# A change to a kernel

A Trainium2 kernel in raw Bass. Each change is traced through the code before it is run; then its result is given, and at the end why.

## The inputs

From the reference program:

~~~python
D_MODEL = 1024
BATCH = 1
SEQ = 512
DEPTH = 1
CHUNK = 64
MIX_WIDTH = D_MODEL
ATTN_WIDTH = MIX_WIDTH // 2
ATTN_HEAD_DIM = 64
ATTN_HEADS = ATTN_WIDTH // ATTN_HEAD_DIM
ATTN_KV_HEADS = max(1, ATTN_HEADS // 4)
ATTN_GROUP = ATTN_HEADS // ATTN_KV_HEADS
WINDOW = 128
WIN_CHUNKS = WINDOW // CHUNK
DN_WIDTH = MIX_WIDTH - ATTN_WIDTH
DN_HEAD_DIM = 128
DN_HEADS = DN_WIDTH // DN_HEAD_DIM
DN_CONV_WIDTH = 4
N_EXPERTS = 32
TOP_K = 4
D_FF = D_MODEL
SWIGLU_LIMIT = 7.0
SWIGLU_ALPHA = 1.702
MOE_BLOCK = 128
NORM_EPS = 1e-6
IN_SIZES = (ATTN_HEADS * ATTN_HEAD_DIM, ATTN_KV_HEADS * ATTN_HEAD_DIM, ATTN_KV_HEADS * ATTN_HEAD_DIM,
            DN_WIDTH, DN_WIDTH, DN_WIDTH, DN_WIDTH, DN_HEADS, DN_HEADS)
IN_WIDTH = sum(IN_SIZES)
IN_SPLITS = tuple(int(s) for s in np.cumsum(IN_SIZES)[:-1])
kernel_name = "hybrid_swa_sink_gdn_moe_block"
_drawn_inputs = setup_inputs
def setup_inputs(seed: int = 0) -> dict:
    key = jax.random.key(seed)
    ks = jax.random.split(key, 18)
    f32 = jnp.float32
    L = DEPTH
    nrm = lambda k, s: jax.random.normal(k, s, f32)
    x = nrm(ks[0], (BATCH, SEQ, D_MODEL))
    norm_mix_w = 1.0 + 0.02 * nrm(ks[1], (L, D_MODEL))
    w_in = nrm(ks[2], (L, D_MODEL, IN_WIDTH)) * D_MODEL ** -0.5
    attn_q_norm_w = 1.0 + 0.02 * nrm(ks[3], (L, ATTN_HEAD_DIM))
    attn_k_norm_w = 1.0 + 0.02 * nrm(ks[4], (L, ATTN_HEAD_DIM))
    attn_sinks = 0.5 * nrm(ks[5], (L, ATTN_HEADS))
    dn_conv_w = nrm(ks[6], (L, DN_CONV_WIDTH, 3 * DN_WIDTH)) * DN_CONV_WIDTH ** -0.5
    dn_a_log = jnp.log(jax.random.uniform(ks[7], (L, DN_HEADS), f32, 1.0, 16.0))
    dt = jnp.exp(jax.random.uniform(ks[8], (L, DN_HEADS), f32, math.log(1e-3), math.log(1e-1)))
    dn_dt_bias = dt + jnp.log(-jnp.expm1(-dt))
    dn_out_norm_w = 1.0 + 0.02 * nrm(ks[9], (L, DN_HEAD_DIM))
    w_out = nrm(ks[10], (L, MIX_WIDTH, D_MODEL)) * MIX_WIDTH ** -0.5
    norm_ffn_w = 1.0 + 0.02 * nrm(ks[11], (L, D_MODEL))
    router_w = nrm(ks[12], (L, D_MODEL, N_EXPERTS)) * D_MODEL ** -0.5
    router_b = 0.01 * nrm(ks[13], (L, N_EXPERTS))
    expert_w_gate_up = nrm(ks[14], (L, N_EXPERTS, D_MODEL, 2 * D_FF)) * D_MODEL ** -0.5
    expert_b_gate_up = 0.01 * nrm(ks[15], (L, N_EXPERTS, 2 * D_FF))
    expert_w_down = nrm(ks[16], (L, N_EXPERTS, D_FF, D_MODEL)) * D_FF ** -0.5
    expert_b_down = 0.01 * nrm(ks[17], (L, N_EXPERTS, D_MODEL))
    return {"x": x, "norm_mix_w": norm_mix_w, "w_in": w_in, "attn_q_norm_w": attn_q_norm_w,
            "attn_k_norm_w": attn_k_norm_w, "attn_sinks": attn_sinks, "dn_conv_w": dn_conv_w,
            "dn_a_log": dn_a_log, "dn_dt_bias": dn_dt_bias, "dn_out_norm_w": dn_out_norm_w,
            "w_out": w_out, "norm_ffn_w": norm_ffn_w, "router_w": router_w, "router_b": router_b,
            "expert_w_gate_up": expert_w_gate_up, "expert_b_gate_up": expert_b_gate_up,
            "expert_w_down": expert_w_down, "expert_b_down": expert_b_down}
def setup_inputs(seed=0):
    import zlib
    import numpy as np
    out = dict(_drawn_inputs(seed))
    spreads = {}
    factors = {'attn_q_norm_w': 5.147,
     'attn_k_norm_w': 6.252,
     'attn_sinks': 8.0,
     'expert_b_gate_up': 8.0,
     'expert_b_down': 8.0,
     'dn_out_norm_w': 2.697,
     'router_b': 3.101}
    for name, (base, spread) in spreads.items():
        noise = np.random.default_rng([zlib.crc32(name.encode()), seed]).standard_normal(out[name].shape)
        drawn = base * np.exp(spread * noise) if base else spread * noise
        out[name] = __import__('jax').numpy.asarray(drawn.astype(out[name].dtype))
    for name, factor in factors.items():
        out[name] = (out[name] * factor).astype(out[name].dtype)
    return out
~~~

## The kernel

This version passes the check below. Parts that the changes do not touch are left out, as marked.

~~~python
from contextlib import ExitStack
import numpy as np
import concourse.bass as bass
from concourse import mybir
from concourse.alu_op_type import AluOpType as ALU
ACT = mybir.ActivationFunctionType
AX = mybir.AxisListType
F32 = mybir.dt.float32
I32 = mybir.dt.int32
U32 = mybir.dt.uint32
P = 128
D = 1024
S = 512
NT = S // P
# ... lines 15 to 19 left out
HD = 4
NE, TOPK = 32, 4
EPS = 1e-6
BT = 32
MAXB = S * TOPK // BT + NE
QW = 256
ROWS = S * 4
PAD_ROW = ROWS
NC = QW // 32
# ... lines 29 to 36 left out
def hybrid_block(nc, x, norm_mix_w, w_in, qn_w, kn_w, sinks, conv_w, a_log, dt_bias, out_norm_w, w_out,
                 norm_ffn_w, router_w, router_b, w_gu, b_gu, w_dn, b_dn, out):
    ctx = ExitStack()
    with ctx:
# ... lines 41 to 43 left out
        def S_(name):
            if name not in sems:
                sems[name] = ctx.enter_context(nc.semaphore(name))
            return sems[name]
# ... lines 48 to 53 left out
        ident = sb("ident", P)
        XG = sb("XG", QW)
        XT = sb("XT", 2 * P)
        GU = sb("GU", 2 * QW)
        SIG = sb("SIG", QW)
        AT = sb("AT", 2 * P)
# ... lines 60 to 65 left out
        LASTB = sb("LASTB", NE + 1, I32)
        GATE = sb("GATE", 4 * TOPK)
# ... lines 68 to 76 left out
        GV, SPT, SPM = small(184, 16), small(200, 16), small(216, 16)
# ... lines 78 to 99 left out
        ONES = W0[:, 21504:21632]
# ... lines 101 to 107 left out
        DZ = W1[:, 6144:8192].rearrange("p (t n) -> p t n", t=NT)
# ... lines 109 to 134 left out
        ZNW = W0[:, 23856:23984]
# ... lines 136 to 138 left out
        HN = [W1[:, 4096 + D * t:4096 + D * t + D] for t in range(NT)]
# ... lines 140 to 147 left out
        RT = W0[:, 20480:22272]
        OH = RT[:, 0:512].rearrange("p (t k e) -> p t k e", t=NT, k=TOPK)
        MASK = RT[:, 512:640].rearrange("p (t e) -> p t e", t=NT)
        IO32 = RT[:, 640:672]
        IOB = RT[:, 800:800 + MAXB + 1]
        ONE32 = RT[:, 900:932]
        STRU = RT[:, 932:1060]
        ONER = RT[:, 1060:1188]
        TOKM = RT[:, 1188:1192]
        PJ, PM4 = RT[:, 1192:1193], RT[:, 1193:1194]
        PJI, PMI = RT[:, 1194:1195].bitcast(I32), RT[:, 1195:1196].bitcast(I32)
        LPAD = RT[:, 1428:1428 + MAXB + 1]
        RK, TPOS, BLK = [RT[:, 1196 + 16 * i:1212 + 16 * i] for i in range(3)]
# ... lines 161 to 166 stand in the diff
        LISTS = W1[:, 20480:24576]
        OHB = LISTS[:, 0:512].rearrange("p (t k e) -> p t k e", t=NT, k=TOPK)
        B1 = LISTS[:, 0:NT * TOPK * (MAXB + 1)].rearrange("p (t k b) -> p t k b", t=NT, k=TOPK)
        EQ, T1, TG = [LISTS[:, 1552 + 512 * i:2064 + 512 * i].rearrange("p (t k m) -> p t k m", t=NT, k=TOPK) for i in range(3)]
        L4, G4 = [LISTS[0:MAXB + 1, 3088 + P * i:3216 + P * i] for i in range(2)]
        GATEB = ident[:, 0:MAXB + 1]
        XGV = XG[:, :].rearrange("p (f c) -> p c f", c=NC)
        XTV = XT[:, :].rearrange("p (c f) -> p c f", c=NC)
        ACTV = GU[:, 0:QW].rearrange("p (f c) -> p c f", c=NC)
        ATV = AT[:, :].rearrange("p (c f) -> p c f", c=NC)
        PS = [ctx.enter_context(nc.psum_tensor(f"PS{i}", [P, 512], F32))[:, :] for i in range(4)]
        PSC = ctx.enter_context(nc.psum_tensor("PSC", [P, 2, 512], F32))
        PS += [PSC[:, 0, :], PSC[:, 1, :]]
        PS += [ctx.enter_context(nc.psum_tensor(f"PS{i}", [P, 512], F32))[:, :] for i in (6, 7)]
        PA = PS[0:2]
        TA, TB, AO, XP = PS[2], PS[3], PS[6], PS[7]
# ... lines 183 to 188 stand in the diff
            a = v.shape[1]
            return v.rearrange("p (a o) -> p a o", o=1).to_broadcast([P, a, n])
        def bm(v, a):
            return v.rearrange("p (o n) -> p o n", o=1).to_broadcast([v.shape[0], a, v.shape[1]])
        def h4(v):
            return v.rearrange("p (h n) -> p h n", h=HD)
# ... lines 195 to 205 left out
        def _(sp):
            def biases(e, p):
                sp.dma_start(BGU[p][0:P:32, :].rearrange("p (g n) -> p g n", g=2),
                             b_gu[e].rearrange("(g j n) -> j g n", g=2, j=4)).then_inc(S_(f"bias_in{p}"), 16)
                sp.dma_start(BDN[p][0:P:32, :], b_dn[e].rearrange("(j n) -> j n", j=4)).then_inc(S_(f"bias_in{p}"), 16)
# ... lines 211 to 216 left out
            def dn_part(e, p, parts, through=None):
                for q in parts:
                    if through is not None:
                        sp.wait_ge(S_("dn_read"), through) if q == 0 else sp.wait_ge(S_("d_ps"), through + 1)
                    sp.dma_start(DNW[p][:, 4 * q:4 * q + 4, :],
                                 w_dn[e].rearrange("(p k) n -> p k n", p=P)[:, 4 * q:4 * q + 4, :]).then_inc(S_(f"dn_in{p}{q}"), 16)
            def small_parameters():
# ... lines 224 to 231 left out
                sp.dma_start(ZNW, rep(out_norm_w)).then_inc(S_("par_in"), 16)
# ... lines 233 to 275 left out
                sp.dma_start(TS[at, :, :, at].rearrange("r c h j -> r (c h) j"),
                             inv_d[at, :].rearrange("s (r j) -> r s j", r=16)).then_inc(S_("sys_moved"), 16)
# ... lines 278 to 284 stand in the diff
            sp.wait_ge(S_("uw_ps"), 2 * NT)
            gu_part(0, 0, [0])
# ... lines 287 to 297 left out
            sp.wait_ge(S_("hn_ready"), NT)
            sp.wait_ge(S_("h_out"), 16 * NT)
# ... lines 300 to 311 stand in the diff
                gu_part(e, p, range(4), through)
                dn_part(e, p, range(2), through)
                sp.wait_ge(S_("y_free"), e - 1)
                biases(e, p)
            with sp.Fori(1, NE // 2) as r:
                reload(2 * r, 0)
                reload(2 * r + 1, 1)
            nb = sp.value_load(LASTB[0:1, NE - 1:NE], min_val=NE - 1, max_val=MAXB - 1) + 1
            sp.wait_ge(S_("scattered"), nb * 16)
            sp.sem_inc(S_("passed"), 1)
        @block.gpsimd
# ... lines 323 to 340 stand in the diff
            g.memset(odd, 1.0).then_inc(S_("p_b"), 1)
            g.wait_ge(S_("p_b"), 2)
            g.affine_select(out=odd, in_=odd, compare_op=ALU.is_ge, fill=0.0, base=0,
                            pattern=[[-32, 4], [0, 16]], channel_multiplier=1).then_inc(S_("p_b"), 1)
            g.wait_ge(S_("p_b"), 3)
            g.affine_select(out=odd, in_=odd, compare_op=ALU.is_ge, fill=0.0, base=15,
                            pattern=[[32, 4], [0, 16]], channel_multiplier=-1).then_inc(S_("p_b"), 1)
            def q_decayed(c):
                g.wait_ge(S_("eg_row"), c + 1)
                g.tensor_tensor(h4(B[c]["QET"]), h4(B[c]["QET"]), QT[:, :, c * P:(c + 1) * P], ALU.mult).then_inc(S_("qet"), 1)
            def corner_masked(c):
                g.wait_ge(S_("li"), 2 * c + 2)
                g.tensor_tensor(h4(B[c]["CT"]), h4(B[c]["LT"]), bm(MSK, HD), ALU.mult).then_inc(S_("ct"), 1)
# ... lines 354 to 370 left out
            g.iota(PJI, pattern=[[0, 1]], base=0, channel_multiplier=1).then_inc(S_("consts"), 1)
            g.iota(TOKM, pattern=[[512, 4]], base=-ROWS, channel_multiplier=4, allow_small_or_imprecise_dtypes=True).then_inc(S_("consts"), 1)
            g.iota(IO32, pattern=[[1, 32]], base=0, channel_multiplier=0, allow_small_or_imprecise_dtypes=True).then_inc(S_("consts"), 1)
            g.iota(IOB, pattern=[[1, MAXB + 1]], base=0, channel_multiplier=0, allow_small_or_imprecise_dtypes=True).then_inc(S_("consts"), 1)
# ... lines 375 to 378 left out
            g.affine_select(out=STRU, in_=STRU, compare_op=ALU.is_gt, fill=0.0, base=0,
                            pattern=[[1, P]], channel_multiplier=-1).then_inc(S_("consts"), 1)
            def normed_out(t):
                g.wait_ge(S_("hn_ready"), t + 1)
                g.dma_start(hn_d[t * 512:(t + 1) * 512, :].rearrange("(p j) n -> p (j n)", j=4), HN[t]).then_inc(S_("hn_out"), 16)
# ... lines 384 to 386 left out
            g.wait_ge(S_("mask"), 2)
            g.tensor_tensor(MSUM[:, 0, :], MASK[:, 0, :], MASK[:, 1, :], ALU.add).then_inc(S_("msum"), 1)
            normed_out(3)
# ... lines 390 to 409 stand in the diff
                if not (isinstance(i, int) and i == 0):
                    g.wait_ge(S_("scattered"), i * 16)
                g.tensor_copy(IDXS[:, :], IDX[:, bass.ds(at, 1)]).then_inc(S_("idx_scat"), 1)
                g.wait_ge(S_("idx_scat"), i + 1)
                g.wait_ge(S_("ys_ready"), i + 1)
                g.sem_inc(S_("passed"), 1)
# ... lines 416 to 424 stand in the diff
            scatter(0)
            with g.Fori(1, ahead + 1) as i:
                next_gather(i + 3)
                scatter(i)
            scatter(ahead + 1)
            scatter(ahead + 2)
        @block.scalar
        def _(a):
            def ut_copies(t):
                for half in range(2):
                    n = 2 * t + half
                    a.wait_ge(S_("ut_ps"), n + 1)
                    a.activation(UT[:, 4 * half:4 * half + 4, t * P:(t + 1) * P], h4(PS[2 + half]), ACT.Copy).then_inc(S_("ut_ready"), 1)
            def tok_unit(n):
# ... lines 439 to 444 left out
                a.activation(dst, PA[n % 2][:, 0:256], ACT.Copy).then_inc(S_("tok_evac"), 1)
# ... lines 446 to 465 left out
            for t in range(NT):
                if t >= 2:
                    a.wait_ge(S_("z_done"), t - 1)
                a.activation(SGZ[t % 2], DZ[:, t, 0:512], ACT.Sigmoid).then_inc(S_("z_sig"), 1)
# ... lines 470 to 577 left out
            for m in range(len(LEVELS) * NT):
# ... lines 579 to 582 left out
                elif lv == 1:
                    a.activation(p1[:, 0:HD * 32], bank[:, 0:HD * 32], ACT.Copy).then_inc(S_("p1_ready"), 1)
                else:
                    a.activation(p1[64:P, :], bank[64:P, 0:HD * 64], ACT.Copy).then_inc(S_("p1_ready"), 1)
            a.wait_ge(S_("q_scale"), 2)
            a.activation(SCQ, SCQ2, ACT.Sqrt).then_inc(S_("q_root"), 1)
            def uw_copies(c):
                a.wait_ge(S_("uw_ps"), 2 * c + 1)
                a.activation(B[c]["USOL"], PS[2], ACT.Copy).then_inc(S_("uw"), 1)
                a.wait_ge(S_("uw_ps"), 2 * c + 2)
                a.activation(B[c]["WT"], PS[3], ACT.Copy).then_inc(S_("uw"), 1)
            def dcat_copy(c):
                a.wait_ge(S_("dcat_ps"), c + 1)
                a.activation(CAT[:, 4:8, c * P:(c + 1) * P], h4(PS[2 + c % 2]), ACT.Copy).then_inc(S_("dcat"), 1)
            def o_copy(c):
                a.wait_ge(S_("o_ps"), c + 1)
                a.activation(OB[:, c, :], PS[6 - 2 * (c % 2)], ACT.Copy).then_inc(S_("o_evac"), 1)
# ... lines 600 to 621 left out
            for t in range(NT):
                a.wait_ge(S_("h_add"), 2 * t + 2)
                a.activation(HN[t], H[t], ACT.Square, accum_out=SSH[:, t:t + 1]).then_inc(S_("ssh"), 1)
                a.wait_ge(S_("meansq"), 2 * NT + 3 + t)
                a.activation(RSH[:, t:t + 1], SSH[:, t:t + 1], ACT.Sqrt).then_inc(S_("sqrt"), 1)
                for half in range(2):
                    a.wait_ge(S_("ht_ps"), 2 * t + half + 1)
                    if t >= 2:
                        a.wait_ge(S_("lg_ps"), t - 1)
                    a.activation(HNT[t % 2][:, 4 * half:4 * half + 4, :], h4(PS[2 + half]), ACT.Copy).then_inc(S_("ht_ready"), 1)
# ... lines 632 to 638 stand in the diff
                a.wait_ge(S_("gate_ready"), i + 1)
                if not (isinstance(i, int) and i == 0):
                    a.wait_ge(S_("act_ready"), i)
                if not isinstance(i, int):
                    a.wait_ge(S_("ys_ready"), i - 1)
                a.activation(SIG[:, :], GU[:, 0:QW], ACT.Sigmoid, scale=ALPHA).then_inc(S_("sig_ready"), 1)
            def y_scale(i):
# ... lines 646 to 649 left out
                a.activation(Y[:, :], SIG[:, :], ACT.Copy, scale=GATEB[:, bass.ds(at, 1)]).then_inc(S_("ys_ready"), 1)
# ... lines 651 to 656 left out
            y_scale(last)
        @block.tensor
# ... lines 659 to 665 stand in the diff
                    n = 2 * t + half
                    if n >= 2:
                        pe.wait_ge(S_("ut_ready"), n - 1)
                    for j in range(4):
                        k = 4 * half + j
                        last = pe.transpose(PS[2 + half][:, j * P:(j + 1) * P], X[:, t, k * P:(k + 1) * P], ident[:, :])
# ... lines 672 to 705 left out
            pe.transpose(XP[:, 0:48], CWR, ident[0:48, 0:48]).then_inc(S_("cw_ps"), 1)
# ... lines 707 to 768 left out
            for i in range(CHU + 2):
# ... lines 770 to 772 left out
                if 2 <= i < NCH + 2:
# ... lines 774 to 781 left out
                    for kv in range(KV):
                        last = mm(AO[64 * kv:64 * kv + 64, 0:256], v[:, 64 * kv:64 * kv + 64], PT[0:k, 256 * kv:256 * kv + 256], True, True)
                    last.then_inc(S_("pv_ps"), 1)
                if i in (1, 2):
                    if i == 2:
                        pe.wait_ge(S_("pt_ready"), 1)
# ... lines 788 to 798 stand in the diff
                    for kv in range(KV):
                        rows = slice(64 * kv, 64 * kv + 64)
                        for hp in range(2):
                            last = mm(PSC[:, kv, hp * P:hp * P + k1 - k0],
# ... lines 803 to 858 left out
            for m in range(STEPS + 1):
                if m < STEPS:
# ... lines 861 to 865 left out
                    else:
                        pe.wait_ge(S_("t_upd"), m - NT + 1)
                        for h in range(HD):
                            for at, to, s in corners(lv):
                                last = pe.matmul(bank[to:to + s, h * s:h * s + s], b["LT"][at:at + s, h * P + to:h * P + to + s],
                                                 b["T"][at:at + s, h * P + at:h * P + at + s], start=True, stop=True,
                                                 tile_position=(at, to), skip_group_check=True)
                    last.then_inc(S_("p1_ps"), 1)
                if m >= 1:
# ... lines 875 to 889 left out
                    elif lv == 1:
                        for h in range(HD):
                            for at, to, s in corners(lv):
                                last = pe.matmul(bank[to:to + s, h * s:h * s + s], b["U"][to:to + s, h * P + to:h * P + to + s],
                                                 b["P1"][to:to + s, h * s:h * s + s], start=True, stop=True,
                                                 tile_position=(to, to), skip_group_check=True)
                    else:
                        for h in range(HD):
                            last = pe.matmul(bank[0:64, h * 64:h * 64 + 64], b["P1"][64:P, h * 64:h * 64 + 64],
                                             b["U"][64:P, h * P + 64:h * P + P], start=True, stop=True,
                                             tile_position=(64, 0), skip_group_check=True)
# ... lines 901 to 978 left out
            def logits(t):
# ... lines 980 to 984 left out
                last.then_inc(S_("lg_ps"), 1)
# ... lines 986 to 1007 left out
            def fill(count):
                for _ in range(count):
                    pe.transpose(PS[1][:, 0:P], ident[:, :], ident[:, :])
# ... lines 1011 to 1017 left out
            mm(COUNT, ONER, MSUM[:, 1, :], True, False)
            mm(RANKS[:, 0, :], STRU, MASK[:, 0, :], True, True)
            mm(RANKS[:, 1, :], ONER, MASK[:, 0, :], True, False)
            mm(RANKS[:, 1, :], STRU, MASK[:, 1, :], False, True)
            mm(RANKS[:, 2, :], ONER, MSUM[:, 0, :], True, False)
            mm(RANKS[:, 2, :], STRU, MASK[:, 2, :], False, True)
            mm(RANKS[:, 3, :], ONER, MSUM[:, 1, :], True, False)
# ... lines 1025 to 1048 stand in the diff
                    pe.wait_ge(S_("gu_evac"), i)
                for k in range(KD):
                    if first_of_expert and k % 2 == 0:
                        pe.wait_ge(S_(f"gu_in{p}{k // 2}"), rnd)
                    for j in range(4):
                        rhs = GUW[p][:, k, :].rearrange("p (g n) -> p g n", g=2)[:, :, j * QW:(j + 1) * QW]
                        last = pe.matmul(GPS[32 * j:32 * j + 32, :].rearrange("p (g n) -> p g n", g=2),
                                         XT[:, 32 * k:32 * k + 32], rhs,
# ... lines 1057 to 1062 stand in the diff
                if rnd is not None:
                    pe.wait_ge(S_(f"dn_in{p}0"), rnd)
                    pe.wait_ge(S_(f"dn_in{p}1"), rnd)
                for k in range(KD):
                    for j in range(4):
                        last = pe.matmul(DPS[32 * j:32 * j + 32, :],
                                         AT[:, 32 * k:32 * k + 32],
# ... lines 1070 to 1073 left out
                last.then_inc(S_("d_ps"), 1)
# ... lines 1075 to 1081 left out
            def expert(e, p, before, rnd, prnd):
                gate_up(before + 1, p, rnd, True, False)
# ... lines 1084 to 1089 stand in the diff
                down(0, 0, 16)
            with pe.If(last > 1):
# ... lines 1092 to 1094 left out
            with pe.Fori(0, NE // 2 - 1) as r:
# ... lines 1096 to 1102 left out
        def _(v):
            stt, tt, ts = v.scalar_tensor_tensor, v.tensor_tensor, v.tensor_scalar
            chain = [0]
            def link(ins):
                chain[0] += 1
                ins.then_inc(S_("v_chain"), 1)
                v.wait_ge(S_("v_chain"), chain[0])
            v.wait_ge(S_("nw_in"), 16)
            for t in range(NT):
                r = RSX[:, t:t + 1]
                v.wait_ge(S_("ssx"), t + 1)
                ts(SSX[:, t:t + 1], SSX[:, t:t + 1], 1.0 / D, EPS, ALU.mult, ALU.add).then_inc(S_("meansq"), 1)
                v.wait_ge(S_("sqrt"), t + 1)
                link(v.reciprocal(r, r))
                stt(out=X[:, t, :], in0=X[:, t, :], scalar=RSX[:, t:t + 1], in1=NW, op0=ALU.mult, op1=ALU.mult).then_inc(S_("u_ready"), 1)
# ... lines 1118 to 1123 left out
            ts(SSA, SSA, 1.0 / DH, EPS, ALU.mult, ALU.add).then_inc(S_("meansq"), 1)
            v.wait_ge(S_("sqrt"), NT + 1)
            link(v.reciprocal(RNA, RNA))
            def qk_normed(t):
# ... lines 1128 to 1130 left out
                tt(q[:, 0:512].rearrange("p (h g d) -> p g h d", h=4, g=2),
                   AQ[:, t, 0:512].rearrange("p (g h d) -> p g h d", g=2, h=4),
                   RNA[:, 10 * t:10 * t + 8].rearrange("p (g h o) -> p g h o", g=2, o=1).to_broadcast([P, 2, 4, 64]), ALU.mult).then_inc(S_("qkn"), 1)
                k = q[:, 512:640].rearrange("p (g d) -> p g d", g=2)
                tt(k, AQ[:, t, 512:640].rearrange("p (g d) -> p g d", g=2), bc(RNA[:, 10 * t + 8:10 * t + 10], 64), ALU.mult).then_inc(S_("qkn"), 1)
                v.wait_ge(S_("qkn"), 3 * t + 2)
                tt(k, k, bm(KWT, 2), ALU.mult).then_inc(S_("qkn"), 1)
            qk_normed(0)
            qk_normed(1)
            for t in range(NT):
                v.wait_ge(S_("z_sig"), t + 1)
# ... lines 1142 to 1148 stand in the diff
            v.wait_ge(S_("dn_vec"), 1)
            link(ts(SPT, SPT, 0.0, None, ALU.max))
            v.wait_ge(S_("dn_act"), 2)
            ts(SPM, SPM, 1.0, None, ALU.add).then_inc(S_("dn_vec"), 1)
            v.wait_ge(S_("dn_act"), 4)
            link(tt(SPT, SPT, SPM, ALU.add))
            v.wait_ge(S_("dn_act"), 3)
            link(ts(AL, AL, -1.0, None, ALU.mult))
            tt(GV.rearrange("p (t h) -> p t h", t=NT), SPT.rearrange("p (t h) -> p t h", t=NT), bm(AL, NT), ALU.mult).then_inc(S_("dn_vec"), 1)
            v.wait_ge(S_("cw_ps"), 1)
# ... lines 1159 to 1162 left out
            def taps(i):
# ... lines 1164 to 1170 left out
                ts(cv, src, CW[:, 36 + tile:37 + tile], None, ALU.mult).then_inc(S_("conv"), 1)
                for j in range(1, 4):
                    v.wait_ge(S_("conv"), 4 * i + j)
                    col = (3 - j) * 12 + tile
                    stt(out=cv[:, j:S], in0=src[:, 0:S - j], scalar=CW[:, col:col + 1], in1=cv[:, j:S],
                        op0=ALU.mult, op1=ALU.add).then_inc(S_("conv"), 1)
# ... lines 1177 to 1185 left out
            def softmax_a(n):
# ... lines 1187 to 1197 left out
                tt(pb, sc, MXS.rearrange("p (k h o) -> p k h o", k=2, o=1).to_broadcast([P, 2, 2, w]), ALU.subtract).then_inc(S_("shifted"), 1)
            def softmax_b(n):
# ... lines 1200 to 1208 left out
                tt(pb, pb, bc(RDEN, w), ALU.mult).then_inc(S_("pnorm"), 1)
            def keys(c):
                tt(h4(B[c]["KA"]), KTM[:, c, :, :], bc(RSK[:, 4 * c:4 * c + 4], P), ALU.mult).then_inc(S_("ka_ready"), 1)
            def differences(c):
                v.wait_ge(S_("grow_ps"), c + 1)
                tt(h4(B[c]["DEC"]), h4(TB), bm(NEGM, HD), ALU.add).then_inc(S_("dsub"), 1)
# ... lines 1215 to 1222 left out
            def att_add(n):
# ... lines 1224 to 1228 left out
                tt(hh, hh, PS[half], ALU.add).then_inc(S_("h_att"), 1)
            for i in range(CHU + 2):
# ... lines 1231 to 1234 left out
                if 1 <= i <= CHU:
                    silu(i - 1)
# ... lines 1237 to 1243 stand in the diff
                    v.wait_ge(S_("dn_vec"), 4)
                    tt(EGD, GLC, GC, ALU.subtract).then_inc(S_("dn_vec"), 1)
                if i == 6:
                    for c in range(NT):
                        v.wait_ge(S_("sq_done"), c + 1)
                        v.tensor_reduce(SSK[:, 4 * c:4 * c + 4], h4(SQK[c]), AX.X, ALU.add).then_inc(S_("ssq"), 1)
                    v.wait_ge(S_("ssq"), NT)
                    v.wait_ge(S_("dn_act"), 1)
                    ts(SSK, SSK, EPS, None, ALU.add).then_inc(S_("meansq"), 1)
                if i == 7:
# ... lines 1254 to 1260 stand in the diff
                    keys(2)
                    keys(3)
                if GROW <= i < GROW + NT:
                    differences(i - GROW)
                if i == 9:
                    v.wait_ge(S_("qss_ps"), HD)
                    ts(SCQ2, XP[:, 0:16], EPS, None, ALU.add).then_inc(S_("q_scale"), 1)
                    v.wait_ge(S_("q_scale"), 1)
                    link(v.reciprocal(SCQ2, SCQ2))
                    ts(SCQ2, SCQ2, 1.0 / P, None, ALU.mult).then_inc(S_("q_scale"), 1)
# ... lines 1271 to 1298 left out
            for m in range(len(LEVELS) * NT):
# ... lines 1300 to 1305 left out
                elif lv == 1:
# ... lines 1307 to 1314 left out
                    for at, to in ((0, 32), (64, 96)):
                        ins = v.transpose(h4(b["U"])[at:at + 32, :, to:to + 32], h4(b["T"])[to:to + 32, :, at:at + 32])
                    ins.then_inc(S_("u_upd"), 1)
                else:
# ... lines 1319 to 1325 stand in the diff
                v.wait_ge(S_("state"), c)
                link(tt(h4(new), h4(old), bc(EGL[:, 4 * c:4 * c + 4], P), ALU.mult))
            def state_added(c):
                new = STATES[(c + 1) % 2]
                v.wait_ge(S_("kv_ps"), c + 1)
                if c:
                    tt(new, new, PS[5], ALU.add).then_inc(S_("state"), 1)
# ... lines 1333 to 1338 left out
            def out_squares(c):
                v.wait_ge(S_("sq_done"), NT + c + 1)
                v.tensor_reduce(SSO[:, 4 * c:4 * c + 4], h4(B[c]["VN"]), AX.X, ALU.add).then_inc(S_("ssq"), 1)
                v.wait_ge(S_("ssq"), NT + c + 1)
                link(tt(SSO[:, 4 * c:4 * c + 4], SSO[:, 4 * c:4 * c + 4], SCQ2[:, 4 * c:4 * c + 4], ALU.mult))
                ts(SSO[:, 4 * c:4 * c + 4], SSO[:, 4 * c:4 * c + 4], 1.0 / P, EPS, ALU.mult, ALU.add).then_inc(S_("meansq"), 1)
            def out_normed(c):
# ... lines 1346 to 1351 left out
                tt(OB[:, c, :], OB[:, c, :], DZ[:, c, 0:512], ALU.mult).then_inc(S_("dn_out"), 1)
# ... lines 1353 to 1371 left out
            tt(RW, RW, bc(FWT, NE), ALU.mult).then_inc(S_("rw_scaled"), 1)
            def top4(t):
                v.wait_ge(S_("lg_ps"), t + 1)
                stt(out=LG[:, t, :], in0=LGP[t % 2], scalar=RSH[:, t:t + 1], in1=RB, op0=ALU.mult, op1=ALU.add).then_inc(S_("logits"), 1)
# ... lines 1376 to 1379 left out
                ts(GATE[:, 4 * t:4 * t + 4], MX8[:, t, 0:4], MX8[:, t, 0:1], None, ALU.subtract).then_inc(S_("v_gate"), 1)
                v.wait_ge(S_("consts"), 8)
                link(tt(OH[:, t], bm(IO32, TOPK), bc(MIF[:, t, 0:TOPK], NE), ALU.is_equal))
                v.tensor_reduce(MASK[:, t, :], OH[:, t].rearrange("p k e -> p e k"), AX.X, ALU.add).then_inc(S_("mask"), 1)
            def normed(t):
                stt(out=HN[t], in0=H[t], scalar=RSH[:, t:t + 1], in1=FW, op0=ALU.mult, op1=ALU.mult).then_inc(S_("hn_ready"), 1)
            for t in range(NT):
                for half in range(2):
                    v.wait_ge(S_("outproj"), 2 * t + half + 1)
                    hh = H[t][:, half * 512:half * 512 + 512]
                    tt(hh, hh, PS[half], ALU.add).then_inc(S_("h_add"), 1)
# ... lines 1391 to 1400 left out
                ts(SSH[:, t:t + 1], SSH[:, t:t + 1], 1.0 / D, EPS, ALU.mult, ALU.add).then_inc(S_("meansq"), 1)
                v.wait_ge(S_("sqrt"), 2 * NT + 3 + t)
                link(v.reciprocal(RSH[:, t:t + 1], RSH[:, t:t + 1]))
                normed(t)
# ... lines 1405 to 1416 stand in the diff
            link(v.tensor_reduce(RK.rearrange("p (t k) -> p t k", t=NT), OHB, AX.X, ALU.add))
# ... lines 1418 to 1425 stand in the diff
                    TPOS.rearrange("p (t k m) -> p t k m", t=NT, m=1).to_broadcast([P, NT, TOPK, BT]), ALU.is_equal))
# ... lines 1427 to 1453 stand in the diff
                    v.wait_ge(S_("at_ready"), i)
                tt(GU[:, :], GPS, BGU[p][:, :], ALU.add).then_inc(S_("gu_evac"), 1)
                v.wait_ge(S_("gu_evac"), i + 1)
                ts(GU[:, 0:QW], GU[:, 0:QW], LIMIT, None, ALU.min).then_inc(S_("gate_ready"), 1)
                x_turn(i + 1)
                ts(GU[:, QW:2 * QW], GU[:, QW:2 * QW], LIMIT, -LIMIT, ALU.min, ALU.max)
                v.wait_ge(S_("sig_ready"), i + 1)
                tt(SIG[:, :], SIG[:, :], GU[:, 0:QW], ALU.mult).then_inc(S_("glu"), 1)
                v.wait_ge(S_("glu"), i + 1)
                stt(out=GU[:, 0:QW], in0=GU[:, QW:2 * QW], scalar=1.0, in1=SIG[:, :], op0=ALU.add, op1=ALU.mult).then_inc(S_("act_ready"), 1)
                v.wait_ge(S_("act_ready"), i + 1)
                v.wait_ge(S_("d_ps"), i + 1)
# ... lines 1466 to 1472 left out
            def y_evac(i, p):
                v.wait_ge(S_("d_ps"), i + 2)
                tt(SIG[:, :], DPS, BDN[p][:, :], ALU.add).then_inc(S_("y_ready"), 1)
# ... lines 1476 to 1523 left out
~~~

## The check

Each version is built for the chip and then run in the instruction-level simulator with its race detector on. The run must end, and the outputs must be finite and agree with the reference within bounds. A version can fail by a data race, a semaphore race, a deadlock, NaN or inf, wrong values, a read of memory that it has not written, or a refusal by the build. The simulator fills memory that was never written with NaN and refuses most reads of bytes that still belong to an earlier tile. The race detector takes semaphore waits and drains, with what follows from them, as order. Queue order serves between TensorE's matmuls and transposes, except in the row-tile case below; on another engine it does not order a compute instruction's write after an earlier compute instruction's read, whatever the distance. It also counts as data races, when nothing orders them, two engines on one PSUM bank and 32-partition quadrant, reads included; two matmuls from different row tiles of one tiling mode into one bank and quadrant; and two Pool instructions in which different Q7 cores both read or both write the same 16 partitions, the cores being counted from each operand's start partition. A wait on an engine's compute instruction covers its earlier compute instructions. Most reads of SBUF or PSUM bytes last written under another tensor's name are refused, padding included.

## Change 1, to the kernel above

~~~diff
--- before.py
+++ after.py
@@ -161,6 +161,8 @@
         RKI = RT[:, 1276:1292].bitcast(I32)
         NBF, BEF, BSF = [RT[:, 1292 + 32 * i:1324 + 32 * i] for i in range(3)]
         NBI = RT[:, 1388:1420].bitcast(I32)
+        SEL = AT[:, 0:P].rearrange("p (t m) -> p t m", t=NT)
+        RANK0 = RT[:, 1748:1752]
         GSUM, GREC = RT[:, 1420:1424], RT[:, 1424:1428]
         MSUM = RT[:, 1556:1620].rearrange("p (t e) -> p t e", t=2)
         BASE = RT[:, 1620:1748].rearrange("p (t e) -> p t e", t=NT)
@@ -183,6 +185,7 @@
         RANKS = PS[6][:, 0:NT * NE].rearrange("p (t e) -> p t e", t=NT)
         COUNT = PS[7][:, 0:NE]
         LISTP, GATEP = PS[3][:, 0:MAXB + 1], PS[2][:, 0:MAXB + 1]
+        XSP = PS[2][:, 0:QW]
         LGP = [PS[5][:, 0:NE], PS[4][:, 0:NE]]
         GPS, DPS, RPS = PS[0], PS[1][:, 0:QW], PS[6][:, 0:P]
         def bc(v, n):
@@ -278,7 +281,7 @@
             sp.dma_start(FW, rep(norm_ffn_w)).then_inc(S_("res_in"), 16)
             sp.wait_ge(S_("sys_moved"), 16 * 18)
             gu_part(0, 0, [3])
-            sp.wait_ge(S_("bias_zeros"), 4)
+            sp.wait_ge(S_("masks"), 5)
             biases(0, 0)
             sp.wait_ge(S_("att_proj"), 2 * NT)
             dn_part(0, 0, [0])
@@ -300,12 +303,13 @@
             sp.wait_ge(S_("ht_ps"), 2 * NT)
             gu_part(1, 1, [2])
             sp.wait_ge(S_("hn_out"), 16 * NT)
-            sp.wait_ge(S_("lg_ps"), NT)
+            sp.wait_ge(S_("xs_ps"), 1)
             gu_part(1, 1, [1])
-            sp.wait_ge(S_("lists_done"), 2)
+            biases(1, 1)
+            sp.wait_ge(S_("lists_done"), 1)
             sp.wait_ge(S_("gathered"), 16)
             dn_part(0, 0, [1])
-            biases(1, 1)
+            sp.wait_ge(S_("lists_done"), 2)
             dn_part(1, 1, [1])
             def reload(e, p):
                 through = sp.value_load(LASTB[0:1, bass.ds(e - 2, 1)], min_val=0, max_val=MAXB - 1) + 1
@@ -323,18 +327,18 @@
         def _(g):
             g.memset(XG[:, :], 0.0).then_inc(S_("p_a"), 1)
             g.memset(ident[:, :], 0.0).then_inc(S_("p_a"), 1)
-            g.memset(ONES, 1.0).then_inc(S_("ones"), 1)
+            g.memset(ONES, 1.0).then_inc(S_("masks"), 1)
             for b in BGU + BDN:
-                g.memset(b[:, :], 0.0).then_inc(S_("bias_zeros"), 1)
+                g.memset(b[:, :], 0.0).then_inc(S_("masks"), 1)
             g.memset(TRIU, 1.0).then_inc(S_("p_a"), 1)
             g.memset(NEGM, 0.0).then_inc(S_("p_a"), 1)
             g.wait_ge(S_("p_a"), 4)
             g.affine_select(out=ident[:, :], in_=ident[:, :], compare_op=ALU.not_equal, fill=1.0, base=0,
-                            pattern=[[-1, P]], channel_multiplier=1).then_inc(S_("ident"), 1)
+                            pattern=[[-1, P]], channel_multiplier=1).then_inc(S_("masks"), 1)
             g.affine_select(out=TRIU, in_=TRIU, compare_op=ALU.is_ge, fill=0.0, base=0,
-                            pattern=[[1, P]], channel_multiplier=-1).then_inc(S_("tri"), 1)
+                            pattern=[[1, P]], channel_multiplier=-1).then_inc(S_("masks"), 1)
             g.affine_select(out=NEGM, in_=NEGM, compare_op=ALU.is_ge, fill=-1e30, base=0,
-                            pattern=[[1, P]], channel_multiplier=-1).then_inc(S_("tri"), 1)
+                            pattern=[[1, P]], channel_multiplier=-1).then_inc(S_("masks"), 1)
             g.memset(MSK, 0.0).then_inc(S_("p_b"), 1)
             g.wait_ge(S_("p_b"), 1)
             odd = MSK.rearrange("p (b two s) -> p b two s", two=2, s=16)[:, :, 1, :]
@@ -390,20 +394,20 @@
             g.wait_ge(S_("mask"), 3)
             g.wait_ge(S_("msum"), 1)
             g.tensor_tensor(MSUM[:, 1, :], MSUM[:, 0, :], MASK[:, 2, :], ALU.add).then_inc(S_("msum"), 1)
+            g.wait_ge(S_("hn_out"), 16 * NT)
             g.wait_ge(S_("lists_done"), 1)
-            g.wait_ge(S_("hn_out"), 16 * NT)
-            ahead = g.value_load(LASTB[0:1, NE:NE + 1], min_val=NE - 3, max_val=MAXB - 3)
             def gather(i):
                 at = within(i, MAXB, "no routing gives more than MAXB blocks, and one is gathered behind them")
                 g.tensor_copy(IDXC[:, 0:1], IDX[:, bass.ds(at, 1)]).then_inc(S_("idx_cur"), 1)
-                g.wait_ge(S_("idx_cur"), i + 1)
+                g.wait_ge(S_("idx_cur"), i)
                 g.sem_inc(S_("passed"), 1)
                 g.indirect_dma_start(out=XG[:, :], out_offset=None, in_=hn_d,
                                      in_offset=bass.IndirectOffsetOnAxis(ap=IDXC[:, 0:1], axis=0),
                                      bounds_check=ROWS - 1, oob_is_err=False).then_inc(S_("gathered"), 16)
             def next_gather(i):
                 g.wait_ge(S_("xt_ready"), i)
-                g.wait_ge(S_("gathered"), i * 16)
+                if not (isinstance(i, int) and i == 1):
+                    g.wait_ge(S_("gathered"), (i - 1) * 16)
                 gather(i)
             def scatter(i):
                 at = within(i, MAXB, "no routing gives more than MAXB blocks")
@@ -416,9 +420,8 @@
                 g.indirect_dma_start(out=acc_d, out_offset=bass.IndirectOffsetOnAxis(ap=IDXS[:, :], axis=0),
                                      in_=Y[:, :], in_offset=None, compute_op=ALU.add,
                                      bounds_check=ROWS - 1, oob_is_err=False).then_inc(S_("scattered"), 16)
-            g.wait_ge(S_("p_a"), 4)
-            gather(0)
             next_gather(1)
+            ahead = g.value_load(LASTB[0:1, NE:NE + 1], min_val=NE - 3, max_val=MAXB - 3)
             next_gather(2)
             g.wait_ge(S_("h_out"), 16 * NT)
             next_gather(3)
@@ -632,7 +635,14 @@
                 a.dma_start(out[t * P:(t + 1) * P, :], H[t]).then_inc(S_("h_out"), 16)
             a.wait_ge(S_("v_gate"), NT)
             a.activation(GATE[:, :], GATE[:, :], ACT.Exp).then_inc(S_("gexp"), 1)
-            a.wait_ge(S_("lists_done"), 1)
+            a.wait_ge(S_("p_a"), 4)
+            a.wait_ge(S_("xs_ps"), 1)
+            a.activation(XG[:, :], XSP, ACT.Copy).then_inc(S_("xs_ready"), 1)
+            a.wait_ge(S_("gate_ps"), 1)
+            a.activation(G4.rearrange("b (j m) -> b j m", j=4), bm(PS[5][0:MAXB + 1, 0:BT], 4), ACT.Copy).then_inc(S_("rows4"), 1)
+            a.wait_ge(S_("gl_ps"), 1)
+            a.activation(GATEB, GATEP, ACT.Copy).then_inc(S_("lists_done"), 1)
+            a.wait_ge(S_("lists_done"), 2)
             last = a.value_load(LASTB[0:1, NE - 1:NE], min_val=NE - 1, max_val=MAXB - 1)
             nb = last + 1
             def sigmoid(i):
@@ -659,7 +669,7 @@
         def _(pe):
             def mm(o, l, r, st, sp_):
                 return pe.matmul(o, l, r, start=st, stop=sp_)
-            pe.wait_ge(S_("ident"), 1)
+            pe.wait_ge(S_("masks"), 6)
             def u_transposes(t):
                 pe.wait_ge(S_("u_ready"), t + 1)
                 for half in range(2):
@@ -788,11 +798,10 @@
                     qk_transposes(i + 1)
                 if i < NCH:
                     if i == 1:
-                        pe.wait_ge(S_("tri"), 2)
-                        pe.wait_ge(S_("ones"), 1)
+                        pe.wait_ge(S_("masks"), 8)
                         pe.wait_ge(S_("dn_vec"), 3)
                         mm(AO[:, 0:16], TRIU, GV, True, True)
-                        mm(AO[:, 16:32], ONES, GV, True, True).then_inc(S_("g_ps"), 1)
+                        mm(AO[:, 16:32], ONES, GV, True, True).then_inc(S_("cw_ps"), 1)
                     if i:
                         pe.wait_ge(S_("shifted"), i)
                     k0, k1 = (i - 1) * CH if i else 0, (i + 1) * CH
@@ -1025,24 +1034,33 @@
             pe.wait_ge(S_("mask"), NT)
             mm(COUNT, ONER, MASK[:, 3, :], False, True).then_inc(S_("count_ps"), 1)
             mm(RANKS[:, 3, :], STRU, MASK[:, 3, :], False, True).then_inc(S_("rank_ps"), 1)
-            fill(16)
+            fill(5)
+            pe.wait_ge(S_("sel_ready"), 1)
+            pe.wait_ge(S_("hn_ready"), NT)
             for t in range(NT):
-                pe.wait_ge(S_("t1_ready"), t + 1)
-                pe.wait_ge(S_("b1_ready"), t + 1)
-                for k in range(TOPK):
-                    last = mm(PS[4][0:MAXB + 1, 0:BT], B1[:, t, k, :], T1[:, t, k, :], t == 0 and k == 0, t == NT - 1 and k == TOPK - 1)
-            last.then_inc(S_("list_ps"), 1)
-            pe.transpose(RPS, ident[:, :], ident[:, :]).then_inc(S_("d_ps"), 1)
-            pe.wait_ge(S_("rows4"), 1)
-            pe.transpose(LISTP, L4, ident[0:MAXB + 1, 0:MAXB + 1]).then_inc(S_("list_t"), 1)
-            pe.wait_ge(S_("tg_ready"), 1)
-            for i in range(4 * TOPK):
-                t, k = i // TOPK, i % TOPK
-                last = mm(PS[5][0:MAXB + 1, 0:BT], B1[:, t, k, :], TG[:, t, k, :], i == 0, i == 4 * TOPK - 1)
-            last.then_inc(S_("gate_ps"), 1)
-            fill(14)
-            pe.wait_ge(S_("rows4"), 2)
-            pe.transpose(GATEP, G4, ident[0:MAXB + 1, 0:MAXB + 1]).then_inc(S_("gl_ps"), 1)
+                for j in range(4):
+                    last = pe.matmul(XSP[32 * j:32 * j + 32, :], SEL[:, t, :], HN[t][:, j * QW:(j + 1) * QW],
+                                     start=t == 0, stop=t == NT - 1, tile_position=(0, 32 * j), skip_group_check=True)
+            last.then_inc(S_("xs_ps"), 1)
+            fill(8)
+            def token_lists():
+                for t in range(NT):
+                    pe.wait_ge(S_("t1_ready"), t + 1)
+                    pe.wait_ge(S_("b1_ready"), t + 1)
+                    for k in range(TOPK):
+                        last = mm(PS[4][0:MAXB + 1, 0:BT], B1[:, t, k, :], T1[:, t, k, :], t == 0 and k == 0, t == NT - 1 and k == TOPK - 1)
+                last.then_inc(S_("list_ps"), 1)
+                pe.transpose(RPS, ident[:, :], ident[:, :]).then_inc(S_("d_ps"), 1)
+            def token_table():
+                pe.wait_ge(S_("rows4"), 1)
+                pe.transpose(LISTP, L4, ident[0:MAXB + 1, 0:MAXB + 1]).then_inc(S_("list_t"), 1)
+            def gate_lists():
+                pe.wait_ge(S_("tg_ready"), 1)
+                for i in range(4 * TOPK):
+                    t, k = i // TOPK, i % TOPK
+                    last = mm(PS[5][0:MAXB + 1, 0:BT], B1[:, t, k, :], TG[:, t, k, :], i == 0, i == 4 * TOPK - 1)
+                last.then_inc(S_("gate_ps"), 1)
+            between = {1: token_lists, 2: token_table, 4: gate_lists}
             def gate_up(i, p, rnd, first_of_expert, first):
                 pe.wait_ge(S_("xt_ready"), i + 1)
                 if not first:
@@ -1057,6 +1075,8 @@
                                          start=(k == 0), stop=(k == KD - 1), tile_position=(0, 32 * j), skip_group_check=True)
                     if k % 2:
                         last.then_inc(S_(f"gu_read{k // 2}" if k < KD - 1 else "gu_ps"), 1)
+                    if first and k in between:
+                        between[k]()
             def down(i, p, rnd):
                 pe.wait_ge(S_("at_ready"), i + 1)
                 pe.wait_ge(S_("y_ready"), i + 1)
@@ -1084,6 +1104,8 @@
                 down(before, 1 - p, prnd)
                 return more_blocks(e, p, before, rnd)
             gate_up(0, 0, 16, True, True)
+            pe.wait_ge(S_("rows4"), 2)
+            pe.transpose(GATEP, G4, ident[0:MAXB + 1, 0:MAXB + 1]).then_inc(S_("gl_ps"), 1)
             last = pe.value_load(LASTB[0:1, 0:1], min_val=0, max_val=MAXB - 1)
             with pe.If(last > 0):
                 gate_up(1, 0, 16, False, False)
@@ -1142,7 +1164,7 @@
                 tt(DZ[:, t, 0:512], DZ[:, t, 0:512], SGZ[t % 2], ALU.mult).then_inc(S_("z_done"), 1)
             v.wait_ge(S_("z_done"), NT)
             for t in range(NT):
-                tt(h4(DZ[:, t, 0:512]), h4(DZ[:, t, 0:512]), bm(ZNW, HD), ALU.mult).then_inc(S_("zw"), 1)
+                tt(h4(DZ[:, t, 0:512]), h4(DZ[:, t, 0:512]), bm(ZNW, HD), ALU.mult).then_inc(S_("z_done"), 1)
             link(tt(SPT.rearrange("p (t h) -> p t h", t=NT), BA[:, :, 4:8], bm(DTB, NT), ALU.add))
             link(ts(SPM, SPT, -1.0, None, ALU.mult))
             tt(SPM, SPM, SPT, ALU.min).then_inc(S_("dn_vec"), 1)
@@ -1237,7 +1259,7 @@
                 if i < NCH:
                     softmax_b(i)
                 if i == 1:
-                    v.wait_ge(S_("g_ps"), 1)
+                    v.wait_ge(S_("cw_ps"), 2)
                     link(v.tensor_copy(GC, AO[:, 0:16]))
                     link(ts(NGC, AO[:, 0:16], -1.0, None, ALU.mult))
                     v.tensor_copy(GLC, AO[:, 16:32]).then_inc(S_("dn_vec"), 1)
@@ -1254,7 +1276,7 @@
                     v.wait_ge(S_("sqrt"), NT + 2)
                     link(v.reciprocal(RSK, RSK))
                     link(tt(RSK, RSK, SB, ALU.mult))
-                    v.wait_ge(S_("tri"), 2)
+                    v.wait_ge(S_("masks"), 8)
                     keys(0)
                     keys(1)
                 if i == 8:
@@ -1319,7 +1341,7 @@
                     ts(h4(b["U"])[0:64, :, 64:P], bank[0:64, 0:HD * 64].rearrange("p (h n) -> p h n", h=HD), -1.0, None, ALU.mult).then_inc(S_("u_upd"), 1)
             att_add(5)
             v.wait_ge(S_("dn_act"), 7)
-            v.wait_ge(S_("zw"), NT)
+            v.wait_ge(S_("z_done"), 2 * NT)
             def state_scaled(c):
                 old, new = STATES[c % 2], STATES[(c + 1) % 2]
                 v.wait_ge(S_("o_ps"), c)
@@ -1405,12 +1427,16 @@
             top4(2)
             top4(3)
             v.wait_ge(S_("count_ps"), 1)
+            v.wait_ge(S_("rank_ps"), 1)
+            link(v.tensor_copy(RANK0, RANKS[:, :, 0:1].rearrange("p t o -> p (t o)")))
+            v.wait_ge(S_("mask"), NT)
+            link(tt(SEL, bm(IO32, NT), bc(RANK0, BT), ALU.is_equal))
+            tt(SEL, SEL, MASK[:, :, 0:1].to_broadcast([P, NT, BT]), ALU.mult).then_inc(S_("sel_ready"), 1)
             link(ts(NBI, COUNT, float(BT - 1), None, ALU.add))
             link(ts(NBI, NBI, 5, None, ALU.logical_shift_right))
             link(ts(NBF, NBI, 1.0, None, ALU.max))
             link(v.tensor_tensor_scan(BEF, ONE32, NBF, 0.0, ALU.mult, ALU.add))
             link(tt(BSF, BEF, NBF, ALU.subtract))
-            v.wait_ge(S_("rank_ps"), 1)
             link(stt(out=BASE, in0=bm(BSF, NT), scalar=float(BT), in1=RANKS, op0=ALU.mult, op1=ALU.add))
             v.wait_ge(S_("mask"), NT)
             link(tt(OHB, OH, BASE.rearrange("p t (o e) -> p t o e", o=1).to_broadcast([P, NT, TOPK, NE]), ALU.mult))
@@ -1418,8 +1444,9 @@
             link(v.tensor_copy(RKI, RK))
             link(ts(RKI, RKI, 5, None, ALU.logical_shift_right))
             link(v.tensor_copy(BLK, RKI))
-            stt(out=TPOS, in0=BLK, scalar=-float(BT), in1=RK, op0=ALU.mult, op1=ALU.add).then_inc(S_("tpos"), 1)
-            v.wait_ge(S_("tpos"), 1)
+            link(stt(out=TPOS, in0=BLK, scalar=-float(BT), in1=RK, op0=ALU.mult, op1=ALU.add))
+            v.wait_ge(S_("xs_ready"), 1)
+            v.transpose(XTV, XGV).then_inc(S_("xt_ready"), 1)
             def blocks_of(t):
                 tt(B1[:, t], bm(IOB, TOPK), bc(BLK[:, 4 * t:4 * t + 4], MAXB + 1), ALU.is_equal).then_inc(S_("b1_ready"), 1)
             link(tt(EQ, IO32.rearrange("p (t k m) -> p t k m", t=1, k=1).to_broadcast([P, NT, TOPK, BT]),
@@ -1427,27 +1454,22 @@
             for t in range(NT):
                 ts(T1[:, t], EQ[:, t], TOKM[:, t:t + 1], None, ALU.mult).then_inc(S_("t1_ready"), 1)
                 blocks_of(t)
-            link(ts(LASTB[:, 0:NE], BEF, -1.0, None, ALU.add))
-            link(ts(LASTB[:, NE:NE + 1], BEF[:, NE - 1:NE], -3.0, None, ALU.add))
             v.wait_ge(S_("gexp"), 1)
             link(v.tensor_reduce(GSUM, GATE[:, :].rearrange("p (t k) -> p t k", t=NT), AX.X, ALU.add))
             link(v.reciprocal(GREC, GSUM))
             link(tt(GATE[:, :].rearrange("p (t k) -> p t k", t=NT), GATE[:, :].rearrange("p (t k) -> p t k", t=NT), bc(GREC, TOPK), ALU.mult))
-            tt(TG, EQ, GATE[:, :].rearrange("p (t k m) -> p t k m", t=NT, m=1).to_broadcast([P, NT, TOPK, BT]), ALU.mult).then_inc(S_("tg_ready"), 1)
             v.wait_ge(S_("list_ps"), 1)
             v.tensor_copy(L4.rearrange("b (j m) -> b j m", j=4), bm(PS[4][0:MAXB + 1, 0:BT], 4)).then_inc(S_("rows4"), 1)
+            link(ts(LASTB[:, 0:NE], BEF, -1.0, None, ALU.add))
+            link(ts(LASTB[:, NE:NE + 1], BEF[:, NE - 1:NE], -3.0, None, ALU.add))
             v.wait_ge(S_("list_t"), 1)
             link(ts(LPAD, LISTP, 0.0, PM4, ALU.is_equal, ALU.mult))
             stt(out=IDX[:, :], in0=LISTP, scalar=PJ, in1=LPAD, op0=ALU.add, op1=ALU.add).then_inc(S_("lists_done"), 1)
-            v.wait_ge(S_("gate_ps"), 1)
-            v.tensor_copy(G4.rearrange("b (j m) -> b j m", j=4), bm(PS[5][0:MAXB + 1, 0:BT], 4)).then_inc(S_("rows4"), 1)
+            tt(TG, EQ, GATE[:, :].rearrange("p (t k m) -> p t k m", t=NT, m=1).to_broadcast([P, NT, TOPK, BT]), ALU.mult).then_inc(S_("tg_ready"), 1)
+            v.wait_ge(S_("lists_done"), 1)
             def x_turn(i):
-                v.wait_ge(S_("gathered"), (i + 1) * 16)
+                v.wait_ge(S_("gathered"), i * 16)
                 v.transpose(XTV, XGV).then_inc(S_("xt_ready"), 1)
-            x_turn(0)
-            v.wait_ge(S_("gl_ps"), 1)
-            v.tensor_copy(GATEB, GATEP).then_inc(S_("lists_done"), 1)
-            v.wait_ge(S_("lists_done"), 2)
             def activate(i, p, first):
                 v.wait_ge(S_("gu_ps"), i + 1)
                 if not first:
~~~

### Trace

1. Hunks in order:
- SEL in AT[:, 0:128], RANK0 in RT 1748:1752; XSP in PS[2][:, 0:256].
- SP: `bias_zeros` 4 becomes `masks` 5; `lg_ps` becomes `xs_ps`; biases(1,1) moves earlier; waits on `lists_done` split into 1 and 2.
- Pool: `ones`, `bias_zeros`, `ident`, `tri` merge into `masks`; gather(0) is gone; `idx_cur` and `gathered` counts shift by one; `ahead` loads later.
- ACT: XG from XSP, G4 from PS[5], GATEB from PS[2].
- PE: `masks` 6 and 8; `g_ps` merges into `cw_ps`; SEL matmuls; list work inside gate_up(0); GATEP transpose after it.
- DVE: `zw` merges into `z_done`; RANK0 and SEL; first transpose without x_turn(0); TG and LASTB reordered; x_turn waits for i*16.

2. Does the merged `masks` count right? ONES gives 1, the four bias memsets 5, ident 6, TRIU 7, NEGM 8. SP waits for 5, PE for 6 then 8, DVE for 8. All increments are on Pool, and a wait on one covers its earlier ones. The name differs from `mask`. `cw_ps`: the CWR transpose gives 1 and the ONES product 2, both on PE; DVE waits for 1, then 2. `z_done`: 4, then 8; ACT asks for 1 and 2, DVE for 4 and 8. These close on the printed waits.

3. Is the selected block right? Block 0 belongs to expert 0, whose BSF is 0, so its slot m is the token of rank m. SEL[p,t,m] = (m == RANKS[p,t,0]) * MASK[p,t,0], so rank 32 or more matches nothing. XSP rows 32j+m receive HN columns j*256 to j*256+255. The gather took hn_d row 4*token+j of 256 floats: the same layout. With fewer than 32 tokens the rows are zero, as the memset had left them.

4. Are the SEL operands legal and ordered? Shapes are [128,4,32] for bm(IO32,4), bc(RANK0,32) and the broadcast MASK. RANK0 reads PS[6] after `rank_ps` and is linked; `mask` NT is waited for; the first SEL write is linked before the multiply. IO32 follows `consts` 8. RANK0 starts where BASE ends (1748) and lies below RT's 1792. The rearrange "p t o -> p (t o)" merges a dimension of one with step 32; whether the builder accepts it is not shown, though a single [32,4] step describes the result.

5. XSP matmuls. PE waits for `sel_ready` and `hn_ready` NT. The four j share one row tile and write quadrants 0 to 3 of PS[2]. The Trainium skill's PSUM page says `first_mm` clears per bank and quadrant, so start at t=0 on each j leaves the other three alone, and t=1..3 accumulate. ACT read PS[2] earlier for HNT; the logits wait on `ht_ready` lies in omitted lines. But ACT's Exp of GATE is not needed to prove it: HNT copies precede logits that consume them, and `mask` NT follows all logits. The operands are fp32 with 256 columns, legal for one bank.

6. XG writers. Pool's memset comes first; ACT waits for `p_a` 4 and `xs_ps` 1. DVE waits for `xs_ready`, transposes, and gives `xt_ready` 1. The gather(1) DMA waits for `xt_ready` 1, so both the ACT write and the DVE read are over. AT is next written in activate(0), after DVE has waited for `xs_ready`, which follows `xs_ps`, so SEL's reads are finished.

7. Counts in the gathers. next_gather(1): no `gathered` wait, `idx_cur` 1, `gathered` becomes 16. next_gather(2): `xt_ready` 2, `gathered` 16, `idx_cur` 2, so IDXC is not replaced under DMA 1. Loop trip i=1: gather 4, waits for 48, inc to 64. The last, gather(ahead+3), waits for (ahead+2)*16. x_turn(1) waits for 16, x_turn(4) for 64. Consistent.

8. Does the interleaving deadlock? DVE needs `xs_ready`, then gives `xt_ready` 1, `t1_ready`, `b1_ready`. PE does k=0,1, token_lists gives `list_ps`; DVE copies L4, `rows4` 1. PE does k=2, token_table, `list_t`; DVE gives `lists_done` 1 and `tg_ready`. PE at k=4 does gate_lists; ACT writes G4, `rows4` 2. PE finishes k=7, transposes GATEP; ACT writes GATEB, `lists_done` 2. DVE's activate(0) waits for `gu_ps` 1, which PE gives before needing it. No circle. SP blocks on `lists_done` 1 while PE needs `gu_in00` to `gu_in03`: parts 0 and 3 are printed earlier; 1 and 2 must be in omitted lines before, since none is printed after.

9. Can the mixed increments of `rows4` or `lists_done` swap? ACT's `rows4` increment follows `gate_ps`, issued after PE waited for `rows4` 1. ACT's `lists_done` increment follows `gate_ps`, after `tg_ready`, after DVE's IDX instruction. Both pairs are ordered.

10. Weight loads over scratch. gu_part(1,1,[1]) covers W1 4096:8192, which is HN if GUW[1] starts at W1's base: DMA reads close with `hn_out` 64, PE reads with `xs_ps`, which also lies behind every logits matmul. dn_part(0,0,[1]) would cover RT: after `lists_done` 1, DVE touches only EQ, GATE and TG. dn_part(1,1,[1]) would cover LISTS: `lists_done` 2 follows `gl_ps`, hence G4's last read. biases(1,1) writes buffers zeroed before `masks` 5.

11. LASTB and ident. LASTB is linked before IDX; Pool reads it after `lists_done` 1, ACT and SP after 2, PE after its `tg_ready` wait. GATEB overwrites ident after `gl_ps`, behind which no printed PE line reads ident; ACT itself waits for `lists_done` 2 before using it as scale. DVE, which now waits only for 1, reads no GATEB.

12. PSUM banks during the interleave: PE accumulates in PS[0]; lists use PS[4], PS[3], PS[5], PS[6]. GATEP's write to PS[2] follows `rows4` 2, hence ACT's XSP read. GPS keeps its partial sums because other starts hit other banks.

13. Nothing followed here fails. The riskiest new access is the weight load over HN while the SEL matmuls read it; `sp.wait_ge(S_("xs_ps"), 1)` closes it. Remaining doubt rests on the size-one rearrange and on omitted lines. The forecast is a pass.

Verdict before the run: it passes the check (chance of passing: 83 in 100).

### Result

The version passed the check. It also gave the right result on a Trainium2 chip.

## Why change 1 passed

A near version failed with a data race:

~~~text
PsumBankConflict: PSUM bank conflict (core 0): PE WRITE(PS6) and the earlier DVE READ(PS6) both use PSUM bank 6, partitions 0-31, and nothing orders them: the earlier instruction is DVE instruction #375 and engine PE is only synchronized with DVE instructions through #369.
[cut]
~~~

From that version to this one:

~~~diff
--- before.py
+++ after.py
@@ -1043,5 +1043,4 @@
                                      start=t == 0, stop=t == NT - 1, tile_position=(0, 32 * j), skip_group_check=True)
             last.then_inc(S_("xs_ps"), 1)
-            pe.transpose(RPS, ident[:, :], ident[:, :]).then_inc(S_("d_ps"), 1)
             fill(8)
             def token_lists():
@@ -1052,4 +1051,5 @@
                         last = mm(PS[4][0:MAXB + 1, 0:BT], B1[:, t, k, :], T1[:, t, k, :], t == 0 and k == 0, t == NT - 1 and k == TOPK - 1)
                 last.then_inc(S_("list_ps"), 1)
+                pe.transpose(RPS, ident[:, :], ident[:, :]).then_inc(S_("d_ps"), 1)
             def token_table():
                 pe.wait_ge(S_("rows4"), 1)
~~~

The easiest place to break was PSUM bank 6. `RPS` is `PS[6][:, 0:P]`, and `RANKS` lies in the same bank. DVE now reads `RANKS` twice: early for `RANK0`, and later in the `BASE` instruction with `in1=RANKS`.

The early signal `sel_ready` covers only the first read. The near version issued `pe.transpose(RPS, ident[:, :], ident[:, :])` right after the selection matmuls, whose newest DVE wait is `sel_ready`. Its message says that PE was synchronized with DVE through #369 and that the earlier read of PS6 was #375. Six DVE instructions follow the `SEL` multiply up to `BASE` (two on `NBI`, then `NBF`, `BEF`, `BSF`, `BASE`), so #369 is likely that multiply and #375 the `BASE` read.

In this version the transpose ends `token_lists()`, behind `pe.wait_ge(S_("t1_ready"), t + 1)` and `pe.wait_ge(S_("b1_ready"), t + 1)`. DVE issues those increments after `BASE`, and a wait on an engine's compute instruction covers its earlier compute instructions. The rule comes from the check and the message; the Trainium skill's PSUM page gives the same one for the chip, where two engines on one bank and quadrant collide, reads included.

The trace in hindsight. The forecast was right. The decisive risk was not followed, however: step 12 lists `PS[6]` among the banks in use but never sets the `RPS` transpose against the later `BASE` read of `RANKS`, and step 13 names the weight load over `HN` as the riskiest access. Step 8, which places `t1_ready` and `b1_ready` and traces the interleaving, holds on recount, as do the gather counts of step 7. Steps 5, 6, 8, 10 and 11 rest partly on left-out lines: the logits wait, the writes of `AT`, the other weight parts, the layout of the weight buffers and later reads of `ident`. The pass settles the doubt of step 4, the rearrange with a dimension of one, and shows no fault in those left-out lines on the run made.

To carry over. When a change adds an early signal for the first of several reads of a PSUM bank, check each later write to that bank by another engine against the last read, not against the one that the new signal covers.
